# A change to a kernel

A Trainium2 kernel in raw Bass. Each change is traced through the code before it is run; then its result is given, and at the end why.

## The inputs

From the reference program:

~~~python
D_MODEL = 1024
BATCH = 1
SEQ = 512
DEPTH = 1
HGRN_HEADS = 4
HGRN_DK = 128
HGRN_DV = 128
HGRN_WIDTH = HGRN_HEADS * HGRN_DV
HGRN_CHUNK = 64
ATT_HEADS = 8
ATT_DH = 64
ATT_WIDTH = ATT_HEADS * ATT_DH
IDX_HEADS = 8
IDX_DIM = 64
TOPK_MAX = 256
Q_BLOCK = 128
N_BUCKETS = 32
MAX_DISTANCE = 128
MIX_WIDTH = HGRN_WIDTH + ATT_WIDTH
FFN_HIDDEN = -(-8 * D_MODEL // (3 * 256)) * 256
EPS = 1e-6
PROJ_SIZES = (HGRN_HEADS * HGRN_DK,
              HGRN_HEADS * HGRN_DK,
              HGRN_WIDTH,
              HGRN_WIDTH,
              ATT_WIDTH,
              ATT_WIDTH,
              ATT_WIDTH,
              IDX_HEADS * IDX_DIM,
              IDX_DIM,
              IDX_HEADS)
PROJ_TOTAL = sum(PROJ_SIZES)
PROJ_SPLITS = tuple(int(v) for v in np.cumsum(PROJ_SIZES)[:-1])
kernel_name = "hymba_hgrn2_dsa_sandwich_block"
_drawn_inputs = setup_inputs
def setup_inputs(seed: int = 0) -> dict:
    key = jax.random.key(seed)
    ks = jax.random.split(key, 14)
    f32 = jnp.float32
    n = lambda k, shape, s: jax.random.normal(k, shape, f32) * s
    return {
        "x": n(ks[0], (BATCH, SEQ, D_MODEL), 1.0),
        "w_in": n(ks[1], (DEPTH, D_MODEL, PROJ_TOTAL), D_MODEL ** -0.5),
        "lb_logits": n(ks[2], (DEPTH + 1, HGRN_HEADS * HGRN_DK), 0.5),
        "hgrn_gnorm": 1.0 + n(ks[3], (DEPTH, HGRN_DV), 0.1),
        "rel_bias": n(ks[4], (N_BUCKETS, ATT_HEADS), 0.5),
        "w_o": n(ks[5], (DEPTH, MIX_WIDTH, D_MODEL), MIX_WIDTH ** -0.5),
        "norm_pre_mix": 1.0 + n(ks[6], (DEPTH, D_MODEL), 0.1),
        "norm_post_mix": 1.0 + n(ks[7], (DEPTH, D_MODEL), 0.1),
        "norm_pre_ffn": 1.0 + n(ks[8], (DEPTH, D_MODEL), 0.1),
        "norm_post_ffn": 1.0 + n(ks[9], (DEPTH, D_MODEL), 0.1),
        "w_gate": n(ks[10], (DEPTH, D_MODEL, FFN_HIDDEN), D_MODEL ** -0.5),
        "w_up": n(ks[11], (DEPTH, D_MODEL, FFN_HIDDEN), D_MODEL ** -0.5),
        "w_down": n(ks[12], (DEPTH, FFN_HIDDEN, D_MODEL), FFN_HIDDEN ** -0.5),
    }
def setup_inputs(seed=0):
    import zlib
    import numpy as np
    out = dict(_drawn_inputs(seed))
    spreads = {}
    factors = {}
    for name, (base, spread) in spreads.items():
        noise = np.random.default_rng([zlib.crc32(name.encode()), seed]).standard_normal(out[name].shape)
        drawn = base * np.exp(spread * noise) if base else spread * noise
        out[name] = __import__('jax').numpy.asarray(drawn.astype(out[name].dtype))
    for name, factor in factors.items():
        out[name] = (out[name] * factor).astype(out[name].dtype)
    return out
~~~

## The kernel

This version passes the check below. Parts that the changes do not touch are left out, as marked.

~~~python
from contextlib import ExitStack
import numpy as np
import concourse.bass as bass
from concourse import mybir
P = 128
F32 = mybir.dt.float32
F32R = mybir.dt.float32r
U32 = mybir.dt.uint32
ALU = mybir.AluOpType
ACT = mybir.ActivationFunctionType
HEADS_A, DK = 4, 128
HEADS_B, DH = 8, 64
TOPK_MAX = 256
N_BUCKETS, MAX_DISTANCE = 32, 128
EPS = 1e-6
FUTURE = -2.0e38
TAKEN = -3.0e38
CLOSED = 1.0e30
def bucket_onehot(seq):
    exact = N_BUCKETS // 2
    n = np.maximum(seq - 1 - np.arange(seq + P), 0)
    large = exact + (np.log(np.maximum(n, 1) / exact) / np.log(MAX_DISTANCE / exact)
                     * (N_BUCKETS - exact) + 1e-9).astype(np.int64)
    bucket = np.where(n < exact, n, np.minimum(large, N_BUCKETS - 1))
    return (np.arange(N_BUCKETS)[:, None] == bucket[None, :]).astype(np.float32)
def hymba_layer(nc, x, w_in, lb_logits, hgrn_gnorm, rel_bias, w_o, norm_pre_mix, norm_post_mix,
                norm_pre_ffn, norm_post_ffn, w_gate, w_up, w_down, onehot, out):
    _, S, D = x.shape
    F = w_gate.shape[2]
    TB = S // P
    KT = D // P
    FT = F // P
    W = HEADS_A * DK
    TOP = min(TOPK_MAX, S // 4)
    assert (S, D, W, TB, KT, FT, TOP) == (512, 1024, 512, 4, 8, 22, 128)
    CH = KT * 256
    x_d, out_d = x[0], out[0]
    wi, wo, wg, wu, wd = w_in[0], w_o[0], w_gate[0], w_up[0], w_down[0]
    NEAR = 2 * P
    grow = nc.dram_tensor("bias_row", [HEADS_B, S + P], F32, kind="Internal").ap()
    vscr = nc.dram_tensor("odd_v_rows", [TB // 2, P, W], F32, kind="Internal").ap()
    vmir = nc.dram_tensor("odd_v_rows_mirror", [TB // 2, P, W], F32, kind="Internal").ap()
    gscr = nc.dram_tensor("bias_by_distance", [HEADS_B, P, NEAR + P], F32, kind="Internal").ap()
    SEG = {"f": W, "q": 0, "i": 2 * W, "g": 3 * W, "aq": 4 * W, "ak": 5 * W, "av": 6 * W, "iq": 7 * W}
    chunks = [("iq", 0), ("iq", 1), ("ikw", 0)]
    chunks += [(s, c) for s in ("f", "q", "i", "av", "g", "aq", "ak") for c in range(2)]
    J_WO = len(chunks)
    chunks += [("wo", c) for c in range(KT // 2)]
    J_FF = len(chunks)
    for c in range(FT // 2):
        chunks += [("gate", c), ("up", c)]
    J_DN = len(chunks)
    chunks += [("down", c) for c in range(FT // 2)]
    NCH = len(chunks)
    IKW = DH + HEADS_B
    groups = []
    for j in range(J_WO):
        for m in range(1 if chunks[j][0] == "ikw" else 2):
            groups.append((j, chunks[j][0], chunks[j][1], m))
    first_group = {}
    for g, (j, kind, c, m) in enumerate(groups):
        first_group.setdefault(kind, g)
    LEVELS = [1, 2, 4, 8, 16, 32, 64]
    G_L0 = first_group["i"] + 1
    LEVEL_AT = {G_L0 + l: l for l in range(len(LEVELS))}
    G_DIAG = G_L0 - 1
    G_ENDS, G_OFF, G_REC, G_YNORM, G_YTURN, G_YGATE = (G_L0 + len(LEVELS) + n for n in (0, 1, 2, 4, 8, 9))
    PAIRS = [(c, s) for c in range(TB) for s in range(c)]
    AHEAD = 3
    G_TOPK = first_group["f"] + 2
    UNITS = TB * HEADS_B
    DOTS = (TB - 1) * HEADS_B
    TURN_LAG, PV_LAG = 3, 5
    unit_order = [(0, h) for h in range(HEADS_B - 2)] + [(1, h) for h in range(5)] + [(0, HEADS_B - 2), (0, HEADS_B - 1)]
    unit_order += [(1, h) for h in range(5, HEADS_B)] + [(b, h) for b in range(2, TB) for h in range(HEADS_B)]
    LAST_KEYS = unit_order.index((0, HEADS_B - 2))
    BESIDE = {len(groups) - 2: (4, range(4)), len(groups) - 1: (3, range(4, 9))}
    Y_A_AT = {23 + 2 * h: h for h in range(HEADS_A)}
    TURN_BANK = (4, 6, 4, 2)
    with ExitStack() as ctx:
        def sb(name, shape, dt=F32):
            return ctx.enter_context(nc.sbuf_tensor(name, shape, dt))
        def sem(name):
            return ctx.enter_context(nc.semaphore(name))
        PS = ctx.enter_context(nc.psum_tensor("PS", [P, 8, 512], F32))
        hT_hi = sb("hT_hi", [P, KT, S], F32R)
        hT_lo = sb("hT_lo", [P, KT, S], F32R)
        raw = sb("raw", [P, 2, CH])
        w_hi = sb("w_hi", [P, 2, CH], F32R)
        w_lo = sb("w_lo", [P, 2, CH], F32R)
        N1, N2 = FT * 2 * S, 7936
        low = ExitStack()
        A1 = low.enter_context(nc.sbuf_tensor("A1", [P, N1], F32))
        low.close()
        with ExitStack() as low:
            low.enter_context(nc.sbuf_tensor("A1_front", [P, 6144], F32))
            QK = low.enter_context(nc.sbuf_tensor("QK", [P, 3, HEADS_B, S], F32R))
        with ExitStack() as low:
            low.enter_context(nc.sbuf_tensor("A1_most", [P, 18432], F32))
            w_x = low.enter_context(nc.sbuf_tensor("w_x", [P, 2, CH], F32R))
        ff = sb("ff", [P, FT, 2, S], F32R)
        A2 = sb("A2", [P, N2])
        ident = sb("ident", [P, P])
        lmask = sb("lmask", [P, len(LEVELS), 2, 64])
        mirror = sb("mirror", [P, P])
        M0 = sb("M0", [P, P])
        iw = sb("iw", [P, TB, HEADS_B])
        ss = sb("ss", [P, 40])
        ms = sb("ms", [P, 40])
# ... lines 110 to 115 left out
        top8 = sb("top8", [P, 8])
        far = sb("far", [P, HEADS_B])
        nm = sb("nm", [P, UNITS])
        sm = sb("sm", [P, UNITS])
        rs = sb("rs", [P, UNITS])
        def a1(o, n):
            return A1[:, o:o + n]
        QS, QX, KS = QK[:, 0], QK[:, 1], QK[:, 2]
        gT, ya, av = a1(0, 2048), a1(2048, 2048), a1(4096, 2048)
        gain_row, ones_row, iwT = A1[0:1, 4096:5120], A1[0:1, 6144:6144 + P], a1(5120, 512)
        V = a1(6144, 2048)
        Z = [a1(8192, 2048), a1(10240, 2048)]
        A = a1(19456, 2048)
        Vn = a1(21504, 1024).rearrange("p (m n) -> p m n", m=2)
        Sd = a1(12288, 2048).rearrange("p (c n) -> p c n", c=TB)
        So = a1(14336, 3072).rearrange("p (i n) -> p i n", i=len(PAIRS))
        UX, LX = a1(17408, 512), a1(17920, 512)
        xin = a1(18432, 4096).rearrange("p (t d) -> p t d", t=TB)
        rl = [a1(18432, 512), a1(18944, 512), a1(3072, 512)]
        DOT_BANK = (4, 5, 7)
        BM = [a1(18432, 512), a1(18944, 512), a1(3072, 512)]
        QK_BANK = (7, 1, 0)
        Pb = [a1(19456 + 512 * i, 512) for i in range(4)]
        PT = [a1(21504 + 512 * i, 512) for i in range(2)]
# ... lines 140 to 144 left out
        DECAY = {1: bT}
# ... lines 146 to 149 left out
        DECAY[P] = eB[:, :, :].rearrange("p h c -> p (h c)")
        oh_sb, tab, g_sb = A2[0:N_BUCKETS, 4096:4736], A2[0:N_BUCKETS, 4736:4744], A2[0:HEADS_B, 4768:5408]
        gain_mid = A2[:, 4096:6144].rearrange("p (a d) -> p a d", a=2)
        sig = [A2[:, 4096:4608], A2[:, 4608:5120]]
        fraw = [A2[:, 5120:5632], A2[:, 5632:6144]]
        SC = {1: A2[:, 6144:6400], 2: A2[:, 6400:6784], 3: A2[:, 6784:7296]}
        gain_out = A2[:, 6144:7168]
        raw_ikw = A2[:, 7296:7296 + KT * IKW]
        Bh = A2[:, 0:4096].rearrange("p (h c) -> p h c", h=HEADS_B)
        junk = a1(18432, 1024)
        junk_mid = a1(10240, 1024)
# ... lines 161 to 171 left out
        STACKED = [g for g in range(len(groups)) if groups[g][1] in ("iq", "ikw", "aq", "ak")]
# ... lines 173 to 249 left out
        def hb(t, h):
            return t[:, h * S:(h + 1) * S]
        def block_done(i):
            if not 0 <= i - PV_LAG < UNITS:
                return None
            b, h = unit_order[i - PV_LAG]
            return b if h == HEADS_B - 1 and b < TB - 1 else None
        def qk_bank(i):
            return 6 if i % 3 == 2 and i < LAST_KEYS else QK_BANK[i % 3]
        def ended(b):
            return unit_order.index((b, HEADS_B - 1)) + 1
        def indexer_beside(g):
            n = (g - first_group["f"]) * KT - 6
            return range(min(max(n, 0), DOTS), min(max(n + KT, 0), DOTS))
        def level_bank(l, p):
            return 4 + 2 * (l % 2) + p
        def last_of_chunk(g):
            return g + 1 == len(groups) or groups[g + 1][0] != groups[g][0]
        def evacuated(eng, g):
            eng.wait_ge(s_ev[g % 4], g // 4 + 1)
        NORMS = [("in", t) for t in range(TB)] + [("hgrn", 0)]
# ... lines 271 to 273 left out
        def norm(kind, t):
            return NORMS.index((kind, t)) + 1
        def turned_to_sbuf(eng, u, copy):
            n = (unit_order[u][0] + 1) * P
            eng.wait_ge(s_ptp, u + 1)
            if u >= 2:
                eng.wait_ge(s_pv, u - 1)
            copy(PT[u % 2][:, 0:n], PS[:, 2 + u % 2, 0:n]).then_inc(s_pts[u % 2], 1)
        def used(eng, j):
            if j < J_WO:
                eng.wait_ge(s_proj, sum(g[0] <= j for g in groups))
            elif j < J_FF:
                eng.wait_ge(*((s_wo, TB) if j >= J_FF - 2 else (s_rows, j - J_WO + 1)))
            elif j < J_DN:
                eng.wait_ge(s_gu, 2 * (j - J_FF + 1))
            else:
                eng.wait_ge(s_rows, KT // 2 - 2 + j - J_DN + 1)
        def raw_src(j):
            kind, c = chunks[j]
            if kind == "ikw":
                return wi[:, 8 * W:8 * W + IKW].rearrange("(k p) n -> p k n", p=P)
            if kind in ("wo", "down"):
                src = wo if kind == "wo" else wd
                return src[c * 2 * P:(c + 1) * 2 * P, :].rearrange("(k p) n -> p k n", p=P)
            if kind in ("i", "av"):
                return wi[c * 4 * P:(c + 1) * 4 * P, SEG[kind]:SEG[kind] + W].rearrange("(k p) n -> p k n", p=P)
            src = {"gate": wg, "up": wu}.get(kind, wi)
            lo = c * 256 + SEG.get(kind, 0)
            return src[:, lo:lo + 256].rearrange("(k p) n -> p k n", p=P)
        J_IKW = 2
        def ring_of(j):
            return j if j < J_IKW else j - 1
        def raw_view(j):
            if j == J_IKW:
                return raw_ikw.rearrange("p (k n) -> p k n", k=KT)
            return view(raw[:, ring_of(j) % 2, :], j)
        def raw_landed(eng, j):
            if j == J_IKW:
                eng.wait_ge(s_ikw, 16)
            else:
                eng.wait_ge(s_raw[ring_of(j) % 2], 16 * (ring_of(j) // 2 + 1))
        W_SLOT = {J_FF - 1: 2, J_FF: 0, J_FF + 1: 1, J_FF + 2: 2}
        def w_slot(j):
            return W_SLOT.get(j, j % 2)
        def slot_free(eng, j):
            before = [i for i in range(j) if w_slot(i) == w_slot(j)]
            if before:
                used(eng, before[-1])
            elif w_slot(j) == 2:
                eng.wait_ge(s_pv, UNITS)
        def w_split(j):
            if w_slot(j) == 2:
                return view(w_x[:, 0, :], j), view(w_x[:, 1, :], j)
            return view(w_hi[:, w_slot(j), :], j), view(w_lo[:, w_slot(j), :], j)
        def view(t, j):
            kind = chunks[j][0]
            if kind == "ikw":
                return t[:, 0:KT * IKW].rearrange("p (k n) -> p k n", k=KT)
            return t.rearrange("p (k n) -> p k n", k={"wo": 2, "down": 2, "i": KT // 2, "av": KT // 2}.get(kind, KT))
        def upper(t, z, c=None):
            return t.rearrange("p (n u z) -> p n u z", u=2, z=z)
        def chunks_of(t, e):
            return t.rearrange("p (m e t) -> p m e t", e=2, t=P)[:, :, e, :]
        def in_row_order(t, e):
            return chunks_of(t, e)[:, :, ::-1] if e else chunks_of(t, e)
        def late(l):
            return Z[l % 2][:, 0:1024]
        def early(l):
            return Z[l % 2][:, 1024:2048]
        def early_rows(t, z, e):
            return chunks_of(t, e).rearrange("p m (n u z) -> p m n u z", u=2, z=z)[:, :, :, e, :]
        def rows_of(t, z, e):
            return t.rearrange("p (m n u z) -> p m n u z", m=HEADS_A * TB // 2, u=2, z=z)[:, :, :, e, :]
# ... lines 347 to 368 left out
        def _(pool):
            n_chain = [0]
            def link(ins):
                n_chain[0] += 1
                ins.then_inc(s_pool, 1)
                pool.wait_ge(s_pool, n_chain[0])
            def inv_of(col):
                pool.tensor_tensor(rstd[:, col:col + 1], ms[:, col:col + 1], mhalf[:, 0:1], ALU.pow).then_inc(s_rs, 1)
            def inv_root(col, n, width):
                link(pool.tensor_scalar(ms[:, col:col + n], ss[:, col:col + n], 1.0 / width, EPS, ALU.mult, ALU.add))
                pool.tensor_tensor(rstd[:, col:col + n], ms[:, col:col + n], mhalf[:, 0:n], ALU.pow).then_inc(s_rs, 1)
# ... lines 380 to 401 left out
            pool.wait_ge(s_grow, 16)
            pool.dma_start(gscr, grow[:, S - NEAR:S + P].unsqueeze(1).to_broadcast([HEADS_B, P, NEAR + P])).then_inc(s_gst, 16)
            for b in (1, 2, 3):
                pool.wait_ge(s_sc, 8 * b)
# ... lines 406 to 420 left out
            pool.wait_ge(s_gst, 16)
            pool.wait_ge(s_off, len(PAIRS))
            for h in range(HEADS_B):
                pool.dma_start(Bh[:, h, S - NEAR:S], bass.AP(tensor=gscr.tensor, offset=h * P * (NEAR + P) + P - 1,
                                                             ap=[[NEAR + P - 1, P], [1, NEAR]])).then_inc(s_bh, 16)
            pool.wait_ge(s_far, 16)
            pool.tensor_copy(Bh[:, :, 0:S - NEAR], far[:, :].unsqueeze(2).to_broadcast([P, HEADS_B, S - NEAR])
                             ).then_inc(s_bfar, 1)
            pool.wait_ge(s_adv, 2)
# ... lines 430 to 436 left out
            pool.wait_ge(s_yn, 1)
            for h in range(HEADS_B):
                evacuated(pool, first_group["aq"] + h // 2)
                pool.tensor_copy(QX[0:DH, h, :], QS[DH:P, h, :].bitcast(F32)).then_inc(s_qx, 1)
                pool.wait_ge(s_qx, h + 1)
            pool.wait_ge(s_bh, 16 * HEADS_B)
            pool.wait_ge(s_bfar, 1)
            for u in range(UNITS):
                b, h = unit_order[u]
                n = (b + 1) * P
                if h == 0 and b:
# ... lines 448 to 452 left out
                M = M0[:, :] if b == 0 else SC[b]
                pool.tensor_tensor(BM[u % 3][:, 0:n], M, Bh[:, h, (TB - 1 - b) * P:S], ALU.subtract).then_inc(s_bm, 1)
            pool.wait_ge(s_bm, UNITS)
            for t in range(TB):
                pool.dma_start(x2[:, t, :], x_d[t * P:(t + 1) * P, :]).then_inc(s_mid, 16)
# ... lines 458 to 467 left out
        def _(act):
            def split(j):
                raw_landed(act, j)
                slot_free(act, j)
                act.activation(w_split(j)[0], raw_view(j), ACT.Copy).then_inc(s_hi, 1)
            def turn_hi(n, banks, t):
                act.wait_ge(s_hps, n + 1)
                act.activation(hT_hi[:, :, t * P:(t + 1) * P],
                               PS[:, banks:banks + 2, :].rearrange("p a (k t) -> p (a k) t", t=P),
                               ACT.Copy).then_inc(s_hhi, 1)
# ... lines 478 to 483 left out
            def square_in(t):
                act.wait_ge(s_x[t], 16)
                if t:
                    act.wait_ge(s_sq, t)
                act.activation(ya[:, 0:D], xin[:, t, :], ACT.Square, accum_out=ss[:, t:t + 1]).then_inc(s_sq, 1)
                act.wait_ge(s_sq, t + 1)
                act.activation(ms[:, t:t + 1], ss[:, t:t + 1], ACT.Copy, scale=1.0 / D, bias=EPS).then_inc(s_ss, 1)
            def split_first(m):
                raw_landed(act, 0)
                cols = slice(m * P, (m + 1) * P)
                act.activation(w_split(0)[0][:, :, cols], raw_view(0)[:, :, cols], ACT.Copy).then_inc(s_hi if m else s_hi_half, 1)
# ... lines 495 to 498 left out
            act.wait_ge(s_gps, 1)
            act.activation(g_sb[:, 0:S], PS[0:HEADS_B, 0, :], ACT.Copy)
            act.activation(g_sb[:, S:S + P], PS[0:HEADS_B, 1, 0:P], ACT.Copy).then_inc(s_gsb, 1)
            turn_hi(1, TURN_BANK[1], 1)
            split_first(0)
# ... lines 504 to 511 left out
            act.dma_start(grow, g_sb).then_inc(s_grow, 16)
            def evac(g, heads=(0, 1)):
                j, kind, c, m = groups[g]
                act.wait_ge(s_proj, g + 1)
                ps = PS[:, g % 4, :]
                done = s_ev[g % 4]
                h = 2 * c + m
                if kind in ("iq", "aq"):
                    if kind == "aq":
                        act.wait_ge(s_o, TB)
                    for e in range(2):
                        scale = -DH ** -0.5 if kind == "aq" else 1.0
                        act.activation(QS[0:DH, 2 * h + e, :], ps[e * DH:(e + 1) * DH, :], ACT.Copy, scale=scale)
                        act.activation(QX[DH:P, 2 * h + e, :], ps[e * DH:(e + 1) * DH, :], ACT.Copy,
                                       scale=scale).then_inc(s_sth, 1)
                elif kind == "ak":
                    for e in heads:
                        act.activation(KS[0:DH, 2 * h + e, :], ps[e * DH:(e + 1) * DH, :], ACT.Copy).then_inc(s_sth, 1)
                elif kind == "ikw":
                    act.wait_ge(s_hx, TB)
                    act.activation(KS[0:DH, 0, :], ps[0:DH, :], ACT.Copy)
                    act.activation(iwT[DH:IKW, :], ps[DH:IKW, :], ACT.Copy).then_inc(s_sth, 2)
                elif kind == "f":
                    if g == first_group["f"]:
                        act.wait_ge(s_grow, 16)
                    act.activation(hb(kT, h), ps, ACT.Sigmoid).then_inc(done, 1)
                elif kind in ("q", "g"):
                    act.activation(hb(qT if kind == "q" else gT, h), ps, ACT.Sigmoid).then_inc(s_sig, 1)
                elif kind == "i":
                    if c == 1:
                        even, odd = (first_group["i"] + 2 * m) % 4, (first_group["i"] + 2 * m + 1) % 4
                        act.activation(V[:, 2 * m * W:(2 * m + 1) * W], PS[:, even, :], ACT.Copy).then_inc(s_ev[even], 1)
                        act.activation(Vn[:, m, :], PS[:, odd, :], ACT.Copy).then_inc(s_ev[odd], 1)
                    if (c, m) == (1, 1):
                        for i in range(4):
                            evacuated(act, first_group["i"] + i)
                        act.dma_start(vscr.rearrange("m p n -> p m n"), Vn).then_inc(s_vs, 16)
                else:
                    for t in (2 * m, 2 * m + 1) if c == 1 else ():
                        b = (first_group["av"] + t) % 4
                        act.activation(av[:, t * W:(t + 1) * W], PS[:, b, :], ACT.Copy).then_inc(s_ev[b], 1)
            def level_operands(l):
                z = LEVELS[l]
                act.wait_ge(s_adv, l + 1)
                if l >= 2:
                    act.wait_ge(s_lvl, TB + 2 * (l - 1))
                act.activation(late(l).rearrange("p (n z) -> p n z", z=z), upper(A, z)[:, :, 1, :], ACT.Copy)
                for e in range(2):
                    o = act.activation(rows_of(early(l), z, e), early_rows(kT, z, e), ACT.Copy)
                o.then_inc(s_Z, 1)
            def y_hi_a(h):
                if h == 0:
                    act.wait_ge(s_yg, TB)
                    used(act, J_WO - 1)
                act.activation(hT_hi[:, h, :], hb(gT, h), ACT.Copy).then_inc(s_yha, 1)
            def y_hi_b(b):
                act.wait_ge(s_ybt, b + 1)
                act.activation(hT_hi[:, 4:8, b * P:(b + 1) * P],
                               PS[:, 6, :].rearrange("p (k t) -> p k t", t=P), ACT.Copy).then_inc(s_yhi, 1)
            def attend(i):
                if i < UNITS:
                    b, h = unit_order[i]
                    n = (b + 1) * P
                    act.wait_ge(s_nm, i + 1)
                    act.activation(Pb[i % 4][:, 0:n], Pb[i % 4][:, 0:n], ACT.Exp, bias=nm[:, i:i + 1], scale=-1.0,
                                   accum_out=sm[:, b * HEADS_B + h:b * HEADS_B + h + 1]).then_inc(s_ex, 1)
                if (i - TURN_LAG) % 2 == 0 and TURN_LAG <= i < UNITS + TURN_LAG:
                    turned_to_sbuf(act, i - TURN_LAG, lambda o, p: act.activation(o, p, ACT.Copy))
                if i in Y_A_AT:
                    y_hi_a(Y_A_AT[i])
                b = block_done(i - 4)
                if b is not None:
                    y_hi_b(b)
            for g, (j, kind, c, m) in enumerate(groups):
                for u in indexer_beside(g):
                    n = (u // 8 + 2) * P
                    act.wait_ge(s_dot, u + 1)
                    if u >= 3:
                        act.wait_ge(s_sc, u - 2)
                    act.activation(rl[u % 3][:, 0:n], PS[:, DOT_BANK[u % 3], 0:n], ACT.Relu).then_inc(s_rl, 1)
                if j + 2 == AHEAD and last_of_chunk(g):
                    split(j + 2)
                if g in BESIDE:
                    units = BESIDE[g][1]
                    for i in units[:-1]:
                        attend(i)
                    evac(g, (0,))
                    attend(units[-1])
                    evac(g, (1,))
                else:
                    evac(g)
                if last_of_chunk(g) and j + 2 <= J_WO and j + 2 != AHEAD:
                    split(j + 2)
                if g + 1 in LEVEL_AT:
                    level_operands(LEVEL_AT[g + 1])
                if g == G_OFF:
                    for i in range(len(PAIRS)):
                        act.wait_ge(s_off, i + 1)
                        act.activation(So[:, i, :], PS[:, 4 + i % 4, :], ACT.Copy).then_inc(s_ofs, 1)
                if g == G_YNORM:
                    act.wait_ge(s_ya, TB)
                    for i in range(16):
                        if i == 8:
                            o.then_inc(s_half, 1)
                            act.wait_ge(s_half, 1)
                        o = act.activation(junk[:, i % 8 * DK:(i % 8 + 1) * DK], ya[:, i * DK:(i + 1) * DK],
                                           ACT.Square, accum_out=ss[:, 16 + i:17 + i])
                    o.then_inc(s_ss, 1)
            for i in range(9, UNITS + PV_LAG):
                attend(i)
            y_hi_b(TB - 1)
            split(J_WO + 1)
# ... lines 624 to 627 left out
            def mean_square(out, src, col):
                if n_squares[0]:
                    act.wait_ge(s_sqm, n_squares[0])
                act.activation(out, src, ACT.Square, accum_out=ss[:, col:col + 1]).then_inc(s_sqm, 1)
                n_squares[0] += 1
                act.wait_ge(s_sqm, n_squares[0])
                act.activation(ms[:, col:col + 1], ss[:, col:col + 1], ACT.Copy, scale=1.0 / D, bias=EPS).then_inc(s_ss, 1)
            def square_mix(k):
                act.wait_ge(s_wo, k + 1)
                mean_square(junk_mid, PS[:, 2 * k:2 * k + 2, :].rearrange("p a n -> p (a n)"), 4 + k)
            def square_x2(k):
                act.wait_ge(s_x2, k + 1)
                mean_square(junk_mid, x2[:, k, :], 8 + k)
# ... lines 641 to 682 left out
        def _(dve):
            n_chain = [0]
            def link(ins):
                n_chain[0] += 1
                ins.then_inc(s_dve, 1)
                dve.wait_ge(s_dve, n_chain[0])
            def split(j):
                dve.wait_ge(s_hi, j + 1)
                hi, lo = w_split(j)
                dve.tensor_tensor(lo, raw_view(j), hi.bitcast(F32), ALU.subtract).then_inc(s_lo, 1)
            def turn_lo(n, banks, t):
                dve.wait_ge(s_hhi, n + 1)
                dve.tensor_tensor(hT_lo[:, :, t * P:(t + 1) * P],
                                  PS[:, banks:banks + 2, :].rearrange("p a (k t) -> p (a k) t", t=P),
                                  hT_hi[:, :, t * P:(t + 1) * P].bitcast(F32), ALU.subtract).then_inc(s_hlo, 1)
            def scale_in(t):
                dve.wait_ge(s_rs, norm("in", t))
                dve.scalar_tensor_tensor(out=xin[:, t, :], in0=xin[:, t, :], scalar=rstd[:, t:t + 1], in1=gain_in,
                                         op0=ALU.mult, op1=ALU.mult).then_inc(s_hx, 1)
            def split_first(m):
                if m:
                    dve.wait_ge(s_hi, 1)
                else:
                    dve.wait_ge(s_hi_half, 1)
                cols = slice(m * P, (m + 1) * P)
                hi, lo = w_split(0)
                dve.tensor_tensor(lo[:, :, cols], raw_view(0)[:, :, cols], hi[:, :, cols].bitcast(F32),
                                  ALU.subtract).then_inc(s_lo if m else s_lo_half, 1)
# ... lines 711 to 733 left out
            def silu_mul(g):
                j, kind, c, m = groups[g]
                n_sig = g - first_group["q"] if kind == "q" else g - first_group["g"] + 4
                dve.wait_ge(s_sig, n_sig + 1)
                dst = hb(qT if kind == "q" else gT, 2 * c + m)
                dve.tensor_tensor(dst, PS[:, g % 4, :], dst, ALU.mult).then_inc(s_ev[g % 4], 1)
            def topk_round(r):
                b, k = r // 16 + 1, r % 16
                if k == 0:
                    dve.wait_ge(s_fut, b)
                link(dve.max(top8[:, :], SC[b]))
                link(dve.match_replace(SC[b], top8[:, :], SC[b], TAKEN))
                if k == 15:
                    dve.tensor_scalar(SC[b], SC[b], 0.5 * (FUTURE + TAKEN), CLOSED, ALU.is_gt,
                                      ALU.mult).then_inc(s_mask, 1)
            rounds = iter(range(48))
            def topk_share(g):
                if g < G_L0 - 1 or G_OFF <= g <= G_YNORM:
                    return (1, 2) if last_of_chunk(g) else (2, 1)
                return (1, 0) if g < G_ENDS else (1, 1)
            def topk_rounds(n):
                for _, r in zip(range(n), rounds):
                    topk_round(r)
            def merge(l):
                z = LEVELS[l]
                dve.wait_ge(s_ma, TB + 2 * l)
                for p in range(TB // 2):
                    dve.wait_ge(s_lvl, TB + 2 * l + p + 1)
                    for e in range(2):
                        v = Sd[:, 2 * p + e, :].rearrange("p (h n u z) -> p h n u z", h=HEADS_A, u=2, z=z)[:, :, :, 1, :]
                        s = PS[:, level_bank(l, p), :].rearrange("p (h e n z) -> p h e n z", h=HEADS_A, e=2, z=z)[:, :, e]
                        m = lmask[:, l, e, :].rearrange("p (n z) -> p n z", z=z).bitcast(U32)
                        m = m.unsqueeze(1).to_broadcast([P, HEADS_A, 64 // z, z])
                        o = dve.copy_predicated(v, m, s)
                    o.then_inc(s_ma, 1)
            def chunk_ends():
                advance(len(LEVELS))
                dve.wait_ge(s_adv, len(LEVELS) + 1)
                dve.wait_ge(s_T, len(LEVELS))
                for h in range(HEADS_A):
                    dve.tensor_scalar(UX[:, h * P:(h + 1) * P], hb(A, h)[:, 3 * P:4 * P], eB[:, h, 2:3], None,
                                      ALU.mult)
                    o = dve.tensor_scalar(LX[:, h * P:(h + 1) * P], hb(kT, h)[:, 0:P], eB[:, h, 1:2], None,
                                          ALU.mult)
                o.then_inc(s_end, 1)
            def diagonal():
                dve.wait_ge(s_const, 3)
                for c in range(TB):
                    dve.wait_ge(s_lvl, c + 1)
                    own = (ident, mirror)[c % 2]
                    dve.copy_predicated(Sd[:, c, :].rearrange("p (h t) -> p h t", t=P),
                                        own[:, :].bitcast(U32).unsqueeze(1).to_broadcast([P, HEADS_A, P]),
                                        PS[:, 4 + c, :].rearrange("p (h t) -> p h t", t=P)).then_inc(s_ma, 1)
            def y_gate():
                for h in range(HEADS_A):
                    evacuated(dve, first_group["g"] + h)
                for t in range(TB):
                    dve.wait_ge(s_yt, t + 1)
                    v = gT.rearrange("p (h t) -> p h t", t=S)[:, :, t * P:(t + 1) * P]
                    dve.scalar_tensor_tensor(out=v, in0=PS[:, 4 + t, :].rearrange("p (h t) -> p h t", t=P),
                                             scalar=gn[:, 0:1], in1=v, op0=ALU.mult, op1=ALU.mult).then_inc(s_yg, 1)
            def stack_lo(g, heads=(0, 1)):
                j, kind, c, m = groups[g]
                before = 2 * STACKED.index(g)
                ps = PS[:, g % 4, :]
                h = 2 * c + m
                scale = -DH ** -0.5 if kind == "aq" else 1.0
                for e in heads[:1] if kind == "ikw" else heads:
                    dve.wait_ge(s_sth, before + (2 if kind == "ikw" else e + 1))
                    p, i = ps[e * DH:(e + 1) * DH, :], 0 if kind == "ikw" else 2 * h + e
                    if kind in ("iq", "aq"):
                        hi = (QX[DH:P, i, :] if e else QS[0:DH, i, :]).bitcast(F32)
                        outs = (QS[DH:P, i, :], QX[0:DH, i, :])
                    else:
                        hi, outs = KS[0:DH, i, :].bitcast(F32), (KS[DH:P, i, :],)
                    for t in outs[:1] if kind == "aq" else outs:
                        o = dve.scalar_tensor_tensor(out=t, in0=p, scalar=scale, in1=hi, op0=ALU.mult,
                                                     op1=ALU.subtract)
                if kind == "ikw" or e == 1:
                    o.then_inc(s_ev[g % 4], 1)
            def evac(g):
                if g in STACKED:
                    stack_lo(g)
                elif groups[g][1] in ("q", "g"):
                    silu_mul(g)
            def advance(l):
# ... lines 820 to 841 left out
            def y_lo_a(h):
                dve.wait_ge(s_yha, h + 1)
                dve.tensor_tensor(hT_lo[:, h, :], hb(gT, h), hT_hi[:, h, :].bitcast(F32), ALU.subtract).then_inc(s_yla, 1)
            def y_lo_b(b):
                dve.wait_ge(s_yhi, b + 1)
                dve.tensor_tensor(hT_lo[:, 4:8, b * P:(b + 1) * P],
                                  PS[:, 6, :].rearrange("p (k t) -> p k t", t=P),
                                  hT_hi[:, 4:8, b * P:(b + 1) * P].bitcast(F32), ALU.subtract).then_inc(s_ylo, 1)
            def y_norm_b(b):
                u = slice(8 * b, 8 * b + 8)
                dve.wait_ge(s_ex, ended(b))
                link(dve.reciprocal(rs[:, u], sm[:, u]))
                dve.wait_ge(s_pv, ended(b))
                if b >= 2:
                    dve.wait_ge(s_ybt, b - 1)
                dve.tensor_tensor(yb[b % 2].rearrange("p (h d) -> p h d", d=DH),
                                  PS[:, 4 + b % 2, :].rearrange("p (h d) -> p h d", d=DH),
                                  rs[:, u].unsqueeze(2).to_broadcast([P, HEADS_B, DH]), ALU.mult).then_inc(s_yb, 1)
            def attend(i):
                if i < UNITS:
                    n = (unit_order[i][0] + 1) * P
                    dve.wait_ge(s_qk, i + 1)
                    dve.wait_ge(s_bm, i + 1)
                    if i >= 4:
                        dve.wait_ge(s_ptp, i - 3)
                    dve.tensor_tensor_reduce(Pb[i % 4][:, 0:n], PS[:, qk_bank(i), 0:n], BM[i % 3][:, 0:n], 1.0,
                                             3.4e38, ALU.add, ALU.min, nm[:, i:i + 1]).then_inc(s_nm, 1)
                if (i - TURN_LAG) % 2 == 1 and TURN_LAG <= i < UNITS + TURN_LAG:
                    turned_to_sbuf(dve, i - TURN_LAG, dve.tensor_copy)
                if i - 2 in Y_A_AT:
                    y_lo_a(Y_A_AT[i - 2])
                b = block_done(i - 1)
                if b is not None:
                    y_norm_b(b)
                b = block_done(i - 6)
                if b is not None:
                    y_lo_b(b)
            for g, (j, kind, _, m) in enumerate(groups):
                if g - 1 == G_DIAG:
                    diagonal()
                elif g - 1 in LEVEL_AT:
                    merge(LEVEL_AT[g - 1])
                if g + 1 in LEVEL_AT:
                    advance(LEVEL_AT[g + 1])
                if g == G_ENDS:
                    chunk_ends()
                if g == G_YGATE:
                    y_gate()
                for u in indexer_beside(g):
                    b, h = u // 8 + 1, u % 8
                    n = (b + 1) * P
                    if u == 0:
                        dve.wait_ge(s_iwp, 1)
                        dve.tensor_scalar(iw[:, :, :], PS[:, 6, 0:TB * HEADS_B].rearrange("p (t h) -> p t h", t=TB),
                                          HEADS_B ** -0.5 * DH ** -0.5, None, ALU.mult).then_inc(s_iws, 1)
                        dve.wait_ge(s_iws, 1)
                    dve.wait_ge(s_rl, u + 1)
                    if h == 0:
                        o = dve.tensor_scalar(SC[b], rl[u % 3][:, 0:n], iw[:, b, h:h + 1], None, ALU.mult)
                    else:
                        dve.wait_ge(s_sc, u)
                        o = dve.scalar_tensor_tensor(out=SC[b], in0=rl[u % 3][:, 0:n], scalar=iw[:, b, h:h + 1],
                                                     in1=SC[b], op0=ALU.mult, op1=ALU.add)
                    o.then_inc(s_sc, 1)
                if j + 2 == AHEAD and last_of_chunk(g):
                    split(j + 2)
                if g in BESIDE:
                    topk_rounds(48)
                    units = BESIDE[g][1]
                    for i in units[:-1]:
                        attend(i)
                    stack_lo(g, (0,))
                    attend(units[-1])
                    stack_lo(g, (1,))
                else:
                    evac(g)
                if g >= G_TOPK:
                    topk_rounds(topk_share(g)[0])
                if g == first_group["q"] - 1:
                    for h in range(HEADS_A):
                        evacuated(dve, first_group["f"] + h)
                        o = dve.tensor_scalar(hb(bT, h), hb(kT, h), lbw[:, 5, h:h + 1], lbw[:, 4, h:h + 1],
                                              ALU.mult, ALU.add)
                    link(o)
                    for e in range(2):
                        o = dve.tensor_scalar(chunks_of(kT, e), in_row_order(bT, e), -1.0, 1.0, ALU.mult, ALU.add)
                    o.then_inc(s_f, 1)
                if g == G_REC:
                    for c in range(TB):
                        dve.wait_ge(s_o, c + 1)
                        dve.tensor_copy(ya[:, c * W:(c + 1) * W], PS[:, 4 + c, :]).then_inc(s_ya, 1)
                if last_of_chunk(g) and j + 2 <= J_WO and j + 2 != AHEAD:
                    split(j + 2)
                if g >= G_TOPK:
                    topk_rounds(topk_share(g)[1])
            for i in range(9, UNITS + PV_LAG):
                attend(i)
            y_norm_b(TB - 1)
            y_lo_b(TB - 1)
            split(J_WO + 1)
            split(J_WO + 2)
            split(J_WO + 3)
            split(J_WO + 4)
            dve.wait_ge(s_mid, 16 * 6)
            def add_mix(k):
                dve.wait_ge(s_ss, norm("mix", k))
                link(dve.tensor_tensor(scr[k], PS[:, 2 * k:2 * k + 2, :].rearrange("p a n -> p (a n)"),
                                       gain_mid[:, 0, :], ALU.mult))
                dve.wait_ge(s_rs, norm("mix", k))
                dve.scalar_tensor_tensor(out=x2[:, k, :], in0=scr[k], scalar=rstd[:, 4 + k:5 + k],
                                         in1=x2[:, k, :], op0=ALU.mult, op1=ALU.add).then_inc(s_x2, 1)
            def norm_x2(k):
                dve.wait_ge(s_rs, norm("ffn", k))
                dve.wait_ge(s_x2, k + 1)
                dve.scalar_tensor_tensor(out=scr[k], in0=x2[:, k, :], scalar=rstd[:, 8 + k:9 + k],
                                         in1=gain_mid[:, 1, :], op0=ALU.mult, op1=ALU.mult).then_inc(s_hx, 1)
# ... lines 958 to 970 left out
            def ff_mul(f):
                dve.wait_ge(s_fs, f + 1)
                link(dve.tensor_tensor(sig[f % 2], PS[:, f % 2, :], sig[f % 2], ALU.mult))
                dve.wait_ge(s_gu, 4 * (f // 2) + 2 + f % 2 + 1)
                if f >= 2:
                    dve.wait_ge(s_fhi, f - 1)
                dve.tensor_tensor(fraw[f % 2], PS[:, 2 + f % 2, :], sig[f % 2], ALU.mult).then_inc(s_fr, 1)
            def ff_lo(f):
                dve.wait_ge(s_fhi, f + 1)
                dve.tensor_tensor(ff[:, f, 1, :], fraw[f % 2], ff[:, f, 0, :].bitcast(F32),
                                  ALU.subtract).then_inc(s_flo, 1)
# ... lines 982 to 1008 left out
        def _(pe):
            def passes(k, lhs, rhs, out, first, last):
                for n, (a, b) in enumerate(((0, 1), (1, 0), (0, 0))):
                    o = pe.matmul(out, lhs[a], rhs[b], start=(first and n == 0), stop=(last and n == 2))
                return o
            def feature_group(w, m, M, bank, lo, hi, done, beside=None):
                for k in range(KT):
                    o = passes(k, [x[:, k, m * M:(m + 1) * M] for x in w],
                               [hT[:, k, lo:hi] for hT in (hT_hi, hT_lo)], PS[0:M, bank, lo:hi],
                               k == 0, k == KT - 1)
                    if k == KT - 1 and done is not None:
                        o.then_inc(done, 1)
                    if beside:
                        beside(k)
            def beside(g):
                if len(indexer_beside(g)):
                    return lambda k: indexer_dot(g, k)
                if g in BESIDE:
                    k0, units = BESIDE[g]
                    return lambda k: attend(units[k - k0]) if 0 <= k - k0 < len(units) else None
                return None
            def project(g):
                j, kind, c, m = groups[g]
                pe.wait_ge(s_lo, j + 1)
                w = w_split(j)
# ... lines 1034 to 1048 left out
            def turn(src, bank):
                for k in range(KT):
                    o = pe.transpose(PS[:, bank + k // 4, (k % 4) * P:(k % 4 + 1) * P],
                                     src[:, k * P:(k + 1) * P], ident[:, :])
                o.then_inc(s_hps, 1)
            def stacked_dots(out, b, h, kh):
                pe.matmul(out, QS[:, h, b * P:(b + 1) * P], KS[:, kh, 0:(b + 1) * P], start=True, stop=False)
                return pe.matmul(out, QX[:, h, b * P:(b + 1) * P], KS[:, kh, 0:(b + 1) * P], start=False, stop=True)
            def indexer_dot(g, k):
                u = (g - first_group["f"]) * KT + k - 6
                if u == 0:
                    evacuated(pe, first_group["ikw"])
                    for t in range(TB):
                        o = pe.transpose(PS[:, 6, t * HEADS_B:(t + 1) * HEADS_B], iwT[DH:IKW, t * P:(t + 1) * P],
                                         ident[DH:IKW, DH:IKW])
                    o.then_inc(s_iwp, 1)
# ... lines 1065 to 1069 left out
            def level(l):
                pe.wait_ge(s_Z, l + 1)
                for p in range(TB // 2):
                    pe.wait_ge(s_ma, TB + 2 * (l - 2) + p + 1)
                    for h in range(HEADS_A):
                        m = h * (TB // 2) + p
                        a = early(l)[:, m * P:(m + 1) * P]
                        o = pe.matmul(PS[:, level_bank(l, p), h * P:(h + 1) * P], a, late(l)[:, m * P:(m + 1) * P],
                                      start=True, stop=True)
                    o.then_inc(s_lvl, 1)
            def diagonals():
                pe.wait_ge(s_iws, 1)
                for h in range(HEADS_A):
                    evacuated(pe, first_group["q"] + h)
                for c in range(TB):
                    for h in range(HEADS_A):
                        o = pe.matmul(PS[:, 4 + c, h * P:(h + 1) * P], hb(kT, h)[:, c * P:(c + 1) * P],
                                      hb(qT, h)[:, c * P:(c + 1) * P], start=True, stop=True)
                    o.then_inc(s_lvl, 1)
            def between_chunks():
                pe.wait_ge(s_end, 1)
                for i, (c, s) in enumerate(PAIRS):
                    if i < 4:
                        pe.wait_ge(s_ma, TB + 2 * len(LEVELS) - (1, 0, 3, 2)[i])
                    else:
                        pe.wait_ge(s_ofs, i - 3)
                    for h in range(HEADS_A):
                        q = UX[:, h * P:(h + 1) * P] if c == 3 and s < 2 else hb(A, h)[:, c * P:(c + 1) * P]
                        k = LX[:, h * P:(h + 1) * P] if c > 1 and s == 0 else hb(kT, h)[:, s * P:(s + 1) * P]
                        o = pe.matmul(PS[:, 4 + i % 4, h * P:(h + 1) * P], k, q, start=True, stop=True)
                    o.then_inc(s_off, 1)
            def recurrence_out():
                pe.wait_ge(s_ofs, len(PAIRS))
                pe.wait_ge(s_ma, 2 * len(LEVELS) + TB)
                for g in range(4):
                    evacuated(pe, first_group["i"] + g)
# ... lines 1106 to 1113 left out
            def turn_y():
                pe.wait_ge(s_yn, 1)
                for t in range(TB):
                    for h in range(HEADS_A):
                        o = pe.transpose(PS[:, 4 + t, h * P:(h + 1) * P],
                                         ya[:, t * W + h * DK:t * W + (h + 1) * DK], ident[:, :])
                    o.then_inc(s_yt, 1)
            def keep_busy(bank, n):
                for _ in range(n):
                    pe.transpose(PS[:, bank, 0:P], ident[:, :], ident[:, :])
            def turn_in(t):
                pe.wait_ge(s_hx, t + 1)
                turn(xin[:, t, :], TURN_BANK[t])
# ... lines 1127 to 1134 left out
            pe.wait_ge(s_small, 64)
            pe.matmul(PS[0:HEADS_B, 0, :], tab, oh_sb[:, 0:S], start=True, stop=True)
            pe.matmul(PS[0:HEADS_B, 1, 0:P], tab, oh_sb[:, S:S + P], start=True, stop=True).then_inc(s_gps, 1)
            turn_in(1)
            pe.wait_ge(s_gsb, 1)
# ... lines 1140 to 1152 left out
            def turn_y_b(b):
                pe.wait_ge(s_yb, b + 1)
                if b >= 1:
                    pe.wait_ge(s_ylo, b)
                for k in range(4):
                    o = pe.transpose(PS[:, 6, k * P:(k + 1) * P], yb[b % 2][:, k * P:(k + 1) * P], ident[:, :])
                o.then_inc(s_ybt, 1)
            def attend(i):
                if i < UNITS:
                    b, h = unit_order[i]
                    if i == 0:
                        pe.wait_ge(s_yg, TB)
                    if b == 0:
                        evacuated(pe, first_group["aq"] + h // 2)
                        evacuated(pe, first_group["ak"] + h // 2)
                        pe.wait_ge(s_qx, h + 1)
                    if i == 1:
                        evacuated(pe, len(groups) - 4)
                    elif i == LAST_KEYS:
                        evacuated(pe, len(groups) - 1)
                    if i >= 3:
                        pe.wait_ge(s_nm, i - 2)
                    stacked_dots(PS[:, qk_bank(i), 0:(b + 1) * P], b, h, h).then_inc(s_qk, 1)
                if i >= PV_LAG:
                    u = i - PV_LAG
                    b, h = unit_order[u]
                    pe.wait_ge(s_pts[u % 2], u // 2 + 1)
                    if u == 0:
                        for g in range(first_group["av"], first_group["av"] + 4):
                            evacuated(pe, g)
                    if h == 0 and b >= 2:
                        pe.wait_ge(s_yb, b - 1)
                    for s in range(b + 1):
                        o = pe.matmul(PS[:, 4 + b % 2, h * DH:(h + 1) * DH], PT[u % 2][:, s * P:(s + 1) * P],
                                      av[:, s * W + h * DH:s * W + (h + 1) * DH], start=(s == 0), stop=(s == b))
                    o.then_inc(s_pv, 1)
                if TURN_LAG <= i < UNITS + TURN_LAG:
                    u = i - TURN_LAG
                    if u < 2:
                        evacuated(pe, len(groups) - 3 + u)
                    pe.wait_ge(s_ex, u + 1)
                    if u >= 2:
                        pe.wait_ge(s_pts[u % 2], u // 2)
                    for s in range(unit_order[u][0] + 1):
                        o = pe.transpose(PS[:, 2 + u % 2, s * P:(s + 1) * P], Pb[u % 4][:, s * P:(s + 1) * P],
                                         ident[:, :])
                    o.then_inc(s_ptp, 1)
                b = block_done(i - 3)
                if b is not None:
                    turn_y_b(b)
            for g in range(2, len(groups)):
                project(g)
                if g in LEVEL_AT:
                    level(LEVEL_AT[g])
                elif g == G_DIAG:
                    diagonals()
                elif g == G_OFF:
# ... lines 1210 to 1216 left out
            def row_block(j, k0, acts, t, first, last, kks=(0, 1)):
                w = w_split(j)
                for kk in kks:
                    k = k0 + kk
                    for half in range(2):
                        o = passes(k, [x[:, t * P:(t + 1) * P] for x in acts(k)],
                                   [x[:, kk, half * 512:(half + 1) * 512] for x in w],
                                   PS[:, 2 * t + half, :], first and kk == 0, last and kk == 1)
                return o
            pe.wait_ge(s_yla, HEADS_A)
            def y_parts(k):
                return hT_hi[:, k, :], hT_lo[:, k, :]
            for c in range(KT // 2 - 2):
                pe.wait_ge(s_lo, J_WO + c + 1)
                for t in range(TB):
                    if c == 0 and t == 0:
                        pe.wait_ge(s_nm, UNITS)
                    elif c == 0 and t == 1:
                        pe.wait_ge(s_pts[0], UNITS // 2)
                        pe.wait_ge(s_pts[1], UNITS // 2)
                    elif c == 0 and t == 2:
                        turn_y_b(TB - 1)
# ... lines 1239 to 1276 left out
            def ff_parts(k):
                return ff[:, k, 0, :], ff[:, k, 1, :]
            C_LAST = FT // 2 - 1
# ... lines 1280 to 1305 left out
_INS = ['x', 'w_in', 'lb_logits', 'hgrn_gnorm', 'rel_bias', 'w_o', 'norm_pre_mix', 'norm_post_mix',
        'norm_pre_ffn', 'norm_post_ffn', 'w_gate', 'w_up', 'w_down']
_OUTS = [((1, 512, 1024), 'float32')]
def kernel(**inputs):
# ... lines 1310 to 1315 left out
    for name in _INS:
        a = _np.ascontiguousarray(inputs[name])
        arrays[f"in_{name}_dram"] = a
        args.append(nc.dram_tensor(f"in_{name}_dram", a.shape, _mybir.dt.from_np(a.dtype), kind="ExternalInput").ap())
    onehot = bucket_onehot(inputs["x"].shape[1])
    arrays["onehot_dram"] = onehot
    args.append(nc.dram_tensor("onehot_dram", onehot.shape, _mybir.dt.from_np(onehot.dtype),
                               kind="ExternalInput").ap())
    for i, (shape, dtype) in enumerate(_OUTS):
        dt = _mybir.dt.from_np(_np.dtype(dtype))
        args.append(nc.dram_tensor(f"out_{i}_dram", shape, dt, kind="ExternalOutput").ap())
# ... lines 1327 to 1331 left out
~~~

## The check

Each version is built for the chip and then run in the instruction-level simulator with its race detector on. The run must end, and the outputs must be finite and agree with the reference within bounds. A version can fail by a data race, a semaphore race, a deadlock, NaN or inf, wrong values, a read of memory that it has not written, or a refusal by the build. The simulator fills memory that was never written with NaN and refuses most reads of bytes that still belong to an earlier tile.

## Change 1, to the kernel above

~~~diff
--- before.py
+++ after.py
@@ -71,8 +71,8 @@
     UNITS = TB * HEADS_B
     DOTS = (TB - 1) * HEADS_B
     TURN_LAG, PV_LAG = 3, 5
-    unit_order = [(0, h) for h in range(HEADS_B - 2)] + [(1, h) for h in range(5)] + [(0, HEADS_B - 2), (0, HEADS_B - 1)]
-    unit_order += [(1, h) for h in range(5, HEADS_B)] + [(b, h) for b in range(2, TB) for h in range(HEADS_B)]
+    unit_order = [(b, h) for b in (0, 1) for h in range(HEADS_B - 2)]
+    unit_order += [(b, h) for b in (0, 1) for h in (HEADS_B - 2, HEADS_B - 1)] + [(b, h) for b in range(2, TB) for h in range(HEADS_B)]
     LAST_KEYS = unit_order.index((0, HEADS_B - 2))
     BESIDE = {len(groups) - 2: (4, range(4)), len(groups) - 1: (3, range(4, 9))}
     Y_A_AT = {23 + 2 * h: h for h in range(HEADS_A)}
@@ -591,12 +591,16 @@
                     act.activation(rl[u % 3][:, 0:n], PS[:, DOT_BANK[u % 3], 0:n], ACT.Relu).then_inc(s_rl, 1)
                 if j + 2 == AHEAD and last_of_chunk(g):
                     split(j + 2)
-                if g in BESIDE:
-                    units = BESIDE[g][1]
-                    for i in units[:-1]:
+                if g == len(groups) - 2:
+                    for i in range(3):
+                        attend(i)
+                    evac(g)
+                    attend(3)
+                elif g == len(groups) - 1:
+                    for i in range(4, 8):
                         attend(i)
                     evac(g, (0,))
-                    attend(units[-1])
+                    attend(8)
                     evac(g, (1,))
                 else:
                     evac(g)
@@ -750,7 +754,7 @@
             def topk_share(g):
                 if g < G_L0 - 1 or G_OFF <= g <= G_YNORM:
                     return (1, 2) if last_of_chunk(g) else (2, 1)
-                return (1, 0) if g < G_ENDS else (1, 1)
+                return (1, 0) if g < G_L0 + 3 else (1, 1)
             def topk_rounds(n):
                 for _, r in zip(range(n), rounds):
                     topk_round(r)
@@ -907,11 +911,16 @@
                     split(j + 2)
                 if g in BESIDE:
                     topk_rounds(48)
-                    units = BESIDE[g][1]
-                    for i in units[:-1]:
+                if g == len(groups) - 2:
+                    for i in range(3):
+                        attend(i)
+                    stack_lo(g)
+                    attend(3)
+                elif g == len(groups) - 1:
+                    for i in range(4, 9):
                         attend(i)
                     stack_lo(g, (0,))
-                    attend(units[-1])
+                    attend(9)
                     stack_lo(g, (1,))
                 else:
                     evac(g)
@@ -934,7 +943,7 @@
                     split(j + 2)
                 if g >= G_TOPK:
                     topk_rounds(topk_share(g)[1])
-            for i in range(9, UNITS + PV_LAG):
+            for i in range(10, UNITS + PV_LAG):
                 attend(i)
             y_norm_b(TB - 1)
             y_lo_b(TB - 1)
~~~

### Trace

1. The diff, in order.
 - Hunk 1: `unit_order` is reordered, which moves `LAST_KEYS` and, through them, `qk_bank`, `block_done` and `ended`.
 - Hunk 2: on ACT, group `len(groups) - 2` now does one whole `evac(g)` between `attend(2)` and `attend(3)`. The last group keeps attend 4..7, evac head 0, attend 8, evac head 1.
 - Hunk 3: `topk_share` gives `(1, 1)` from `G_L0 + 3` rather than `G_ENDS` (SC buffers, s_fut, s_mask).
 - Hunk 4: DVE does attend 0..2, whole `stack_lo`, attend 3; then attend 4..8, `stack_lo` head 0, attend 9, `stack_lo` head 1.
 - Hunk 5: the DVE tail loop starts at 10.

2. Numbers. The groups are iq 0..3, ikw 4, f 5..8, q 9..12, i 13..16, av 17..20, g 21..24, aq 25..28, ak 29..32, so `len(groups)` is 33. The new order is units 0..5 = (0,0..5), 6..11 = (1,0..5), 12 = (0,6), 13 = (0,7), 14 = (1,6), 15 = (1,7), and from 16 on (2,0), and so forth. `LAST_KEYS` goes from 11 to 12. In the old order (0,7) was unit 12 and (1,7) unit 15. All 32 units appear once.

3. PSUM banks of the scores. `qk_bank(11)` is now 6 (11 < 12), and bank 0 is first used at i = 14. Group 32 lies in bank 32 % 4 = 0, and PE waits `evacuated(pe, len(groups) - 1)` at i = 12, before that use. Does unit 11 in bank 6 collide with unit 8 there? PE at i = 11 waits `s_nm >= 9`, which is unit 8's read. The next user of bank 6 is `turn_y_b(0)`, behind `s_yb >= 1`, which DVE raises well after its unit 11 read. Bank 6 is ordered.

4. Keys. Unit 11 is (1,5) and needs `KS[:, 5]`, from group 31. Units 4 and 5 are (0,4) and (0,5), whose `evacuated(pe, first_group["ak"] + h // 2)` names group 31, so unit 11 follows. Units 14 and 15 need heads 6 and 7, covered by the group 32 wait at unit 12. `QX` heads are covered by `s_qx >= h + 1` at the b = 0 units, each of which precedes its b = 1 unit.

5. Group 31 on ACT and DVE. Does a whole `evac(31)` before attend 3 stall? It waits `s_proj >= 32`, raised by PE's k = 7 pass, which comes after PE attend 0..2 (k = 4, 5, 6) and before PE attend 3. PE attend 0..2 need nothing from that evacuation. PE attend 4 (unit 4, and `evacuated(len - 3 + 1)`) then finds group 31 finished. No cycle arises here.

6. Group 32. DVE attend 8 needs `s_ptp >= 5`, from PE attend 7, and `s_qk >= 9` and, for the turn of u = 5, `s_ptp >= 6` and `s_pv >= 4`, all from PE attend 8, which waits `s_nm >= 6`, `s_ex >= 6` and `s_pts[1] >= 2` (u = 3, turned by DVE in attend 6). DVE attend 9 needs `s_qk >= 10` and `s_ptp >= 6`. PE attend 9 reaches its score after `s_nm >= 7` and does not wait for group 32. ACT's `evac(32, (1,))` follows its attend 8, which needs `s_nm >= 9`, raised before `stack_lo(32, (0,))`. DVE's tail then begins at 10, so no unit is lost or doubled.

7. Top-k. `G_L0` is 14, so the higher share begins at group 17 instead of 21. The iterator holds 48 rounds whichever share draws them, and each block still begins with `dve.wait_ge(s_fut, b)`. `SC` sums finish with the 24 dots around the f groups. `topk_rounds(48)` drains what remains. The change moves only DVE order. The left-out `advance`, `indexer_dot` and Pool lines 448 to 452 are not guessed at.

8. Per-block ends. `block_done(x)` returns b when unit x − 5 is (b, 7) and b < 3. The uses are:
 - DVE `y_norm_b`: `block_done(i - 1)`, so i = unit + 6.
 - PE `turn_y_b`: `block_done(i - 3)`, so i = unit + 8.
 - ACT `y_hi_b`: `block_done(i - 4)`, so i = unit + 9.
 - DVE `y_lo_b`: `block_done(i - 6)`, so i = unit + 11.
 Block 0 now ends at unit 13: y_norm 19, turn 21, y_hi 22, y_lo 24. Block 1 ends at unit 15: y_norm 21, turn 23, y_hi 24, y_lo 26.

9. Block 0 first. At DVE i = 19, `y_norm_b(0)` waits `s_ex >= ended(0) = 14` (ACT attend 13) and `s_pv >= 14` (PE attend 18). Both arrive. PE at i = 21 runs the product for unit 16 = (2,0), which waits `s_yb >= 1`, already raised in DVE attend 19, and then `turn_y_b(0)`. ACT attend 22 does `y_hi_b(0)` after `s_ybt >= 1`. So far progress continues.

10. Block 1's turn. With blocks 0 and 1 now ending two units apart rather than three, can `turn_y_b(1)` find `s_ylo` raised? At the end of PE attend 23 it executes `pe.wait_ge(s_yb, 2)` and then, since b >= 1, `pe.wait_ge(s_ylo, 1)`. The increment of `s_ylo` is in `y_lo_b(0)`, placed at the end of DVE attend 24. That attend begins with `dve.wait_ge(s_qk, i + 1)`, i.e. `s_qk >= 25`. The 25th increment comes from `stacked_dots(...).then_inc(s_qk, 1)` in PE attend 24, which follows `turn_y_b(1)` in PE's stream.

11. The cycle: PE at the end of attend 23 waits for `s_ylo` 1; DVE at the start of attend 24 waits for `s_qk` 25; PE cannot issue that score before its own wait is met. Could another path raise either semaphore? The printed `s_ylo` increment is only in `y_lo_b`, and the calls are attend's and the final `y_lo_b(TB - 1)`, later still. `s_qk` is raised once per unit in PE's attend. The call site of PE attend 9 on is left out, but attend 23's trailing code precedes attend 24 in any ascending loop. The wait sits on the issuing stream, so a later score cannot overtake it: the Trainium skill's TensorE page lets only LDWEIGHTS be pulled ahead, with MATMULs in program order.

12. Cross-check with the old order. Block 0 ended at unit 12, so `y_lo_b(0)` ran in DVE attend 23, whose `s_qk >= 24` PE attend 23 raises at its beginning, before `turn_y_b(1)`. That closed with exactly no slack, and the move by one unit removes it. Later blocks end at 23 and 31, far apart, so they are not the issue.

13. Weighing. Banks, keys, the evacuation order and the top-k shares close by the waits quoted. The cycle between PE attend 23 and DVE attend 24 is met on every schedule, as it depends only on issue order and counts. Nothing found is met earlier. The forecast is a deadlock: TensorE and VectorE wait on `s_ylo` and `s_qk` for ever, and the other engines starve behind them.

Verdict before the run: it deadlocks (chance of passing: 3 in 100).

### Result

The version deadlocked.

~~~text
DeadlockException: Deadlock detected!
simulate(): machine quiescent with 39 timeline(s) still parked — deadlock:
  core 0 I-1882: parked on SemWait { wait: SyncWait { sync_type: semaphore, id: 171, ant_name: Some("logits_psum"), wait_mode: sem_ge_imm, wait_value: Some(25), wait_reg: None }, receive_overhead_ns: 11 }
  core 0 I-3761: parked on SemWait { wait: SyncWait { sync_type: semaphore, id: 183, ant_name: Some("attention_yT_lo_ready"), wait_mode: sem_ge_imm, wait_value: Some(1), wait_reg: None }, receive_overhead_ns: 29 }
  core 0 I-404: parked on SemWait { wait: SyncWait { sync_type: semaphore, id: 172, ant_name: Some("neg_max"), wait_mode: sem_ge_imm, wait_value: Some(25), wait_reg: None }, receive_overhead_ns: 35 }
[cut]
~~~

## Trying a fix

Steps 10 and 11 found this fault: `logits_psum` at 25 is VectorE's `s_qk` wait in attend 24, `attention_yT_lo_ready` at 1 is TensorE's `s_ylo` wait in `turn_y_b(1)`, and `neg_max` at 25 is an `s_nm` wait behind them.

~~~diff
--- before.py
+++ after.py
@@ -878,5 +878,5 @@
                 if b is not None:
                     y_norm_b(b)
-                b = block_done(i - 6)
+                b = block_done(i - 5)
                 if b is not None:
                     y_lo_b(b)
~~~

`y_lo_b(0)` moves to the end of VectorE's attend 23. Its `s_qk >= 24` is raised before `turn_y_b(1)`, and its `s_yhi` comes from ScalarE's attend 22. Blocks 1 and 2 move to attends 25 and 33, each one after its `y_hi_b`, so no new cycle appears. The data waits and increment counts are unchanged. The risk left is a race or stall in unprinted lines, such as Pool's or `advance`, which the deadlock could have hidden. Chance of passing: 88 in 100.

The patched version passed the check.

The run confirms that `y_lo_b` one attend earlier ends the deadlock, and that the new `unit_order`, `topk_share` and evacuation order pass beside it. It does not clear the left-out lines for other orders, and the patched version was not run on a chip. The patch cures the fault and gives up no part of the change, only one attend of slack: VectorE now meets the `s_yhi` wait before its attend 24. No other printed place needs mending.

## Why change 1 failed

The rule is the code's own: a wait must not stand in an engine's stream before work that the wait's setter itself needs first. Before the change, the three-unit distance between the ends of blocks 0 and 1 kept `y_lo_b(0)` in an attend whose score TensorE had already issued. A chip would hang too: the Trainium skill's debugging page lists unsatisfiable semaphore waits as a cause of hangs.

The trace in hindsight. The forecast of a deadlock was right, and steps 8, 10 and 11 decided it. Recounting gives the same unit ends, attend numbers and group count.

Step 11 leaned on a left-out line, the PE call site from attend 9 on, and assumed an ascending loop there; the parked values agree with it. Step 7 left `advance`, `indexer_dot` and part of Pool unexamined. The deadlocked run alone does not clear them, but the patched version keeps the new `unit_order` and `topk_share` and passed the check.

To carry over. When a work order is permuted under fixed pipeline lags, recompute for each pair of neighbouring blocks the iteration of every per-block call on each engine, and check that a wait's setter does not first need a later iteration of the waiting engine.
